# A change to a kernel

A Trainium2 kernel in raw Bass for eight cores. Each change is traced through the code before it is run; then its result is given, and at the end why.

## The inputs

From the reference program:

~~~python
D_MODEL = 1024
BATCH = 8
SEQ = 2048
DEPTH = 2
DEC_BATCH = 1
DEC_SEQ = 16384
CHUNK = 128
D_A = D_MODEL // 2
A_HEAD_DIM = 128
A_HEADS = D_A // A_HEAD_DIM
D_B = D_MODEL // 2
B_GROUP_DIM = 128
B_GROUPS = D_B // B_GROUP_DIM
D_PROJ_AB = 2 * D_A + D_B
D_MIX_AB = D_A + D_B
D_C = D_MODEL
CONV_W = 3
D_FF = ((8 * D_MODEL // 3 + 127) // 128) * 128
N_EVEN = (DEPTH + 1) // 2
N_ODD = DEPTH // 2
EPS = 1e-6
def setup_inputs(seed: int = 0) -> dict:
    key = jax.random.key(seed)
    ks = jax.random.split(key, 20)
    f32 = jnp.float32
    nrm = lambda k, shape, scale: jax.random.normal(k, shape, f32) * scale
    return {
        "x_prompt": jax.random.normal(ks[0], (BATCH, SEQ, D_MODEL), f32),
        "x_sample": jax.random.normal(ks[1], (DEC_BATCH, DEC_SEQ, D_MODEL), f32),
        "norm_mix": 1.0 + nrm(ks[2], (DEPTH, D_MODEL), 0.02),
        "w_in_ab": nrm(ks[3], (N_EVEN, D_MODEL, D_PROJ_AB), D_MODEL ** -0.5),
        "sgu_gain": 1.0 + nrm(ks[4], (N_EVEN, A_HEADS, A_HEAD_DIM), 0.02),
        "w_s": nrm(ks[5], (N_EVEN, A_HEADS, CHUNK, CHUNK), CHUNK ** -0.5),
        "b_s": 1.0 + nrm(ks[6], (N_EVEN, A_HEADS, CHUNK), 0.02),
        "w_out_ab": nrm(ks[7], (N_EVEN, D_MIX_AB, D_MODEL), D_MIX_AB ** -0.5),
        "w_in_c": nrm(ks[8], (N_ODD, D_MODEL, 3 * D_C), D_MODEL ** -0.5),
        "conv_w_c": nrm(ks[9], (N_ODD, CONV_W, D_C), CONV_W ** -0.5),
        "conv_b_c": nrm(ks[10], (N_ODD, D_C), 0.02),
        "w_out_c": nrm(ks[11], (N_ODD, D_C, D_MODEL), D_C ** -0.5),
        "norm_ffn": 1.0 + nrm(ks[12], (DEPTH, D_MODEL), 0.02),
        "w_up": nrm(ks[13], (DEPTH, D_MODEL, 2 * D_FF), D_MODEL ** -0.5),
        "ffn_conv_w": nrm(ks[14], (DEPTH, CONV_W, 2 * D_FF), CONV_W ** -0.5),
        "ffn_conv_b": nrm(ks[15], (DEPTH, 2 * D_FF), 0.02),
        "w_down": nrm(ks[16], (DEPTH, D_FF, D_MODEL), D_FF ** -0.5),
        "final_norm": 1.0 + nrm(ks[17], (D_MODEL,), 0.02),
    }
~~~

## The kernel

This version passes the check below. Parts that the changes do not touch are left out, as marked.

~~~python
import numpy as np
import ml_dtypes
import concourse.bass as bass
import concourse.mybir as mybir
from concourse.bass_utils import run_bass_kernel_spmd
F32 = mybir.dt.float32
BF16 = mybir.dt.bfloat16
AF = mybir.ActivationFunctionType
ALU = mybir.AluOpType
AX = mybir.AxisListType
NPBF = ml_dtypes.bfloat16
D = 1024
# ... lines 13 to 18 left out
TW = 412
# ... lines 20 to 25 left out
HC = 6
EPS = 1e-6
SLABS = ("p", "s")
NST = 3
NBF = 6
# ... lines 31 to 34 left out
for _k in ([("wf", j) for j in range(4)] + [("wv", j) for j in range(4)] + [("wu", j) for j in range(4)]
           + [("wfT", g) for g in range(4)] + [("oab", o) for o in range(8)]
           + [("oc", o) for o in range(8)] + [("cin", j, x) for j in range(8) for x in range(3)]
           + [("up", l, i, x) for l in range(2) for i in range(NFC) for x in range(2)]
           + [("dn", l, g, o) for l in range(2) for g in range(3) for o in range(8)]
           + [("dl", l, h) for l in range(2) for h in range(4)] + [("edg", x) for x in range(2)]):
# ... lines 41 to 51 left out
def build_program():
# ... lines 53 to 73 left out
    XR = nc.alloc_sbuf_tensor("XR", [128, 8 * W], F32)
    HR = nc.alloc_sbuf_tensor("HR", [128, 8 * 2304], BF16)
    BR = nc.alloc_sbuf_tensor("BR", [128, 8 * W], BF16)
    WST = [nc.alloc_sbuf_tensor("WST%d" % i, [128, 1024], F32) for i in range(NST)]
    WBF = [nc.alloc_sbuf_tensor("WBF%d" % i, [128, 1024], BF16) for i in range(NBF)]
    SCR = nc.alloc_sbuf_tensor("SCR", [128, 17408 + 12 * TW], BF16)
# ... lines 80 to 99 left out
    BIG = BR[:, :].rearrange("p (c n) -> p c n", c=8)
# ... lines 101 to 105 left out
    SQ = SCR[:, 17408:17408 + 8 * TW].rearrange("p (c n) -> p c n", c=8)
    RS2 = [f32_of(SCR, 17408 + (8 + 2 * i) * TW, TW) for i in range(2)]
    CG, CV, SG = [[f32_of(SCR, 2 * CW * (3 * x + i), CW) for i in range(3)] for x in range(3)]
    HT = [f32_of(SCR, 18 * CW + 2 * TW * i, TW) for i in range(8 - HC)]
    XA = [f32_of(SCR, 9216 + 2048 * i, 1024) for i in range(2)]
    XH = [SCR[:, 13312 + 1024 * i:14336 + 1024 * i] for i in range(2)]
    ZB = [SCR[:, 15360 + 1024 * i:16384 + 1024 * i] for i in range(2)]
    WVU = SCR[:, 0:8192].rearrange("p (w c n) -> p w c n", w=2, c=8)
    TAB = SCR[:, 8192:16384].rearrange("p (t b k) -> p t b k", t=4, b=4)
    PB = [SCR[:, 8192 + 4096 * i:12288 + 4096 * i].rearrange("p (c r k) -> p c r k", c=8, r=2) for i in range(2)]
    T1 = f32_of(SCR, 16384, 512)
    PP = [SCR[:, 17408 + 2048 * i:19456 + 2048 * i] for i in range(2)]
    LOOP = {"p": (BR, 4 * W), "s": (SCR, 8192)}
# ... lines 119 to 121 left out
    YR = [SCR[:, 2048 * i:2048 * i + 2048].rearrange("p (b k) -> p b k", b=4) for i in range(4)]
# ... lines 123 to 131 left out
    wplan, wat = [], {}
    def plan(key, unit, ncols):
        n = sum(1 for w in wplan if w[3] is not None)
        wat[key] = len(wplan)
        wplan.append((key, UNITS[unit], ncols, None if key[0] in ("wv", "wu", "edg") else n))
# ... lines 137 to 140 left out
    def plan_ffn(s, l):
        for g in range(4):
            for n, i in enumerate(GROUPS[g]):
                for x in range(2):
                    plan(("up", s, l, i, x), ("up", l, i, x), 1024)
                if g and n == 1:
                    for o in range(8):
                        plan(("dn", s, l, g - 1, o), ("dn", l, g - 1, o), 768)
        for h in range(4):
            plan(("dl", s, l, h), ("dl", l, h), 1024)
    FRONT_UNITS = {"p": ("wv", "wu", "wf"), "s": ("wfT", "wv", "wu")}
    for s in SLABS:
# ... lines 153 to 155 left out
        if s == "s":
            for x in range(2):
                plan(("edg", s, x), ("edg", x), 1024)
        plan_lin("oab", s)
        plan_ffn(s, 0)
        for j in range(8):
            for x in range(3):
                plan(("cin", s, j, x), ("cin", j, x), 1024)
        plan_lin("oc", s)
        plan_ffn(s, 1)
    NW = len(wplan)
    by_slot = {w[3]: w[0] for w in wplan if w[3] is not None}
    def wslot(key):
        return WBF[wplan[wat[key]][3] % NBF]
# ... lines 170 to 174 left out
    def first_ups(l):
        f = [("up", l, 0, t) for t in range(3)]
        more = [("up", l, 1, t) for t in range(3)]
        for t in (3, 4):
            more += [("up", l, 0, t), ("up", l, 1, t)]
        return f, more
    def lin_to_norm(c, n, m):
        out = [("lin", (c, 0), o, t) for o in range(8) for t in range(3)]
        out += [("mask", m, 0), ("sq", n, 0)]
        hq = []
        for o in range(8):
            for t in (3, 4):
                out.append(("lin", (c, 1), o, t))
                out += hq[:2 if o < 7 else 4]
                del hq[:2 if o < 7 else 4]
            if o in (0, 3, 6):
                k = o // 3
                out += [("ns", n, k), ("rs", n, k)]
                if k < 2:
                    out.append(("sq", n, k + 1))
                hq = [("h", n, k, ch) for ch in range(8)]
        return out + hq + [("sq", n, 3), ("mask", m, 1)]
    def down_to_norm(l, n, m):
        out = []
        for t in range(5):
            for o in range(8):
                out.append(("lin", ("dl", l), o, t))
# ... lines 202 to 209 left out
            if t < 4:
                out.append(("sq", n, t))
        return out
    def ffn_steps(l, first_done):
        out = []
        for g in range(4):
            for k, i in enumerate(GROUPS[g]):
                out += [("up", l, i, t) for t in range(5) if not (first_done and i < 2)]
                if g and k == 1:
                    out += [("lin", ("dn", l, g - 1), o, t) for o in range(8) for t in range(5)]
        return out
    def with_sq4(x, n):
        k = x.index(("rs", n, 3))
        return x[:k + 1] + [("sq", n, 4)] + x[k + 1:]
# ... lines 224 to 230 left out
        for n, st in enumerate(base):
# ... lines 232 to 235 left out
    def uv_tile(s, T):
        nq = UVT[s][T][1]
        out = [("vv", T, 0)]
        before = T > 0
# ... lines 240 to 243 left out
        if before:
            out.append(("sp", T - 1, pq - 1))
            out += [("gt", T - 1, o) for o in range(4)]
# ... lines 247 to 257 left out
    def uv_end(s):
        T = len(UVT[s]) - 1
        nq = UVT[s][T][1]
        return [("sp", T, nq - 2), ("sp", T, nq - 1)] + [("gt", T, o) for o in range(4)]
    def front_p():
        out = [("sq", 4, 0)] + root(0) + [("sq", 4, 1)] + hs(0) + root(1) + [("sq", 4, 2)] + hs(1)
        out += root(2) + [("sq", 4, 3)] + spread(uv_tile("p", 0), hs(2))
        out += root(3) + [("sq", 4, 4)] + spread(uv_tile("p", 1), hs(3))
# ... lines 266 to 278 left out
    def front_s():
        out = [("wp", g, k) for g in range(4) for k in range(4)]
        for G in range(8):
            for p in range(8):
                j = 8 * G + p
                out.append(("zb", j))
# ... lines 285 to 290 left out
        out += [("sq", 4, 5), ("zp", 7)] + root(5) + [("sq", 4, 0)] + hs(5) + root(0) + [("sq", 4, 1)] + hs(0)
        out += root(1) + [("sq", 4, 2)] + root(2) + [("sq", 4, 3)] + spread(uv_tile("s", 0), hs(1) + hs(2))
        out += root(3) + [("sq", 4, 4)] + spread(uv_tile("s", 1), hs(3))
        out += root(4) + spread(uv_tile("s", 2), hs(4)) + uv_tile("s", 3) + uv_tile("s", 4) + uv_end("s")
        return out + [("hz",)]
    def after_front():
# ... lines 297 to 300 left out
        out += with_sq4(norm_tail([("mc", 0, t) for t in range(3)], [("mc", 0, 3), ("mc", 0, 4)], 0), 0)
        out += [("mc", j, t) for j in range(1, 8) for t in range(5)]
# ... lines 303 to 306 left out
        for t in (3, 4):
            out += [("ns", 3, t), ("rs", 3, t)]
            if t == 3:
                out.append(("sq", 3, 4))
            out += [("h", 3, t, c) for c in range(8)]
        return out
    A_SHARE = {"up": 0.9, "dn": 0.7, "mc": 2.9}
    def with_first_stage(steps):
        def room(st):
            if st[0] == "up" and st[2] >= 2:
                return A_SHARE["up"]
            if st[0] == "lin" and st[1][0] == "dn":
                return A_SHARE["dn"]
            if st[0] == "mc" and st[1] >= 1:
                return A_SHARE["mc"]
# ... lines 322 to 324 left out
        for st in steps:
            out.append(st)
            have += room(st)
            while u < 128 and have >= (u + 0.5) * per:
# ... lines 329 to 337 left out
    every_lin = every("lin")
    every_up = every("up")
    every_mc = every("mc")
    every_ns = every("ns")
    every_vv = every("vv")
    every_gt = every("gt")
# ... lines 344 to 350 left out
    S_pool0 = Sig(nc, "pool_memsets", range(6))
# ... lines 352 to 355 left out
    S_win = [Sig(nc, "weights_in%d" % m, range(m, NW, NST), 16) for m in range(NST)]
    S_wbf = Sig(nc, "weights_cast", [k for k in range(NW) if wplan[k][0][0] != "edg"])
# ... lines 358 to 367 left out
    S_gb = Sig(nc, "gate_bias", every("gt"))
    S_gt = Sig(nc, "gate_done", every("gt"))
# ... lines 370 to 410 left out
    S_hd = Sig(nc, "h_low_chunks", every_ns)
    S_hp = Sig(nc, "h_high_chunks", [k for k in every_ns if k[2] < 5])
    S_hg = Sig(nc, "h_high_gain", [k for k in every("h") if k[3] >= HC and k[2] < 5])
# ... lines 414 to 439 left out
    def last_user(key):
        if key[0] == "wf":
            return S_fm[3, 3]
        if key[0] == "wfT":
            return S_wpm[key[2], 3]
        if key[0] == "up":
            return (S_ug, S_uv)[key[4]][(*key[1:4], 4)]
        if key[0] == "cin":
            return S_qm[(*key[1:3], 4)]
        if key[0] == "dn":
            return S_lm[key[1], key[0:1] + key[2:4], key[4], 4]
        if key[0] == "dl":
            return S_lm[key[1], ("dl", key[2]), 2 * key[3] + 1, 4]
        return S_lm[key[1], (key[0], key[2]), key[3], 2 if key[2] == 0 else 4]
    def lin_weight(s, c, o):
        if c[0] == "dn":
            g = GROUPS[c[2]]
            return ("dn", s, c[1], c[2], o), [(i % 8, slice(k * 128, (k + 1) * 128)) for k, i in enumerate(g)]
        if c[0] == "dl":
            b = 128 * (o % 2)
            return ("dl", s, c[1], o // 2), [(i % 8, slice(k * 256 + b, k * 256 + b + 128)) for k, i in enumerate(GROUPS[3])]
        return (c[0], s, c[1], o), [(k, slice(k * 128, (k + 1) * 128)) for k in range(8)]
    lin_bank = {k: n % 6 for n, k in enumerate(every_lin)}
    def x_ready(s, n, t):
# ... lines 464 to 470 left out
        c = [("oab", 0 if t < 3 else 1), ("dl", 0), ("oc", 0 if t < 3 else 1), ("dl", 1)][m]
# ... lines 472 to 478 left out
    def sp_program(e):
        nxt = {"k": 0}
        def weights_to(k):
            while nxt["k"] <= min(k, NW - 1):
                kk = nxt["k"]
                m = kk % NST
                if kk >= NST:
                    if wplan[kk - NST][0][0] == "edg":
                        e.wait_ge(*S_hd["s", 4, 5])
                    else:
                        e.wait_ge(*S_wbf[kk - NST])
                n = wplan[kk][2]
                e.dma_start(out=WST[m][:, 0:n], in_=wpack[wplan[kk][1], :, 0:n]).then_inc(S_win[m].s, 16)
                nxt["k"] += 1
        def x_tile(s, t):
            t0, tn = TT[t]
            if s == "p":
                lo, hi = max(t0, HALO), min(t0 + tn, HALO + 2048)
                e.dma_start(out=X[:, :, lo:hi], in_=xt[s][:, :, lo - HALO:hi - HALO]).then_inc(S_xin[t].s, 16)
            else:
                e.wait_ge(*S_yst[t]["p"])
                e.dma_start(out=X[:, :, t0:t0 + tn], in_=xt[s][:, :, t0:t0 + tn]).then_inc(S_xin[t].s, 16)
        x_tile("p", 0)
        consts = [(gvec[:, :], gvec_d.rearrange("p a b -> p (a b)")), (gain[:, :], gain_d[:, :]),
                  (T1, wsT_d.rearrange("q h p -> q (h p)")), (bias[:, :], bias_d.rearrange("p a b -> p (a b)")),
                  (ccw[:, :], ccw_d.rearrange("p a b -> p (a b)")), (ccb[:, :], ccb_d[:, :]),
                  (fcw[:, :], fcw_d.rearrange("p l a b -> p (l a b)")), (fcb[:, :], fcb_d.rearrange("p l b -> p (l b)")),
                  (CDt[:, :], CD_d.rearrange("p a b -> p (a b)")), (WAt[:, :], WA_d[:, :]),
                  (maskt["p"][:, :], maskd["p"].rearrange("p c m -> p (c m)")),
                  (maskt["s"][:, :], maskd["s"].rearrange("p c m -> p (c m)"))]
        for dst, src in consts:
            e.dma_start(out=dst, in_=src).then_inc(S_const.s, 16)
        x_tile("p", 1)
        weights_to(2)
        x_tile("p", 2)
        weights_to(wat["wv", "p", 3] + 1)
        x_tile("p", 3)
        weights_to(wat["wu", "p", 3])
        x_tile("p", 4)
        e.dma_start(out=SCR[:, 8192:16384], in_=TAB_d[:, :]).then_inc(S_tab.s, 16)
        weights_to(wat["dl", "p", 1, 3])
        e.wait_ge(*S_uv["p", 1, NFC - 1, 4])
        e.dma_start(out=MB, in_=MB_d[:, :]).then_inc(S_mb.s, 16)
        weights_to(wat["wfT", "s", 3])
        e.wait_ge(*S_lm["p", ("dl", 1), 7, 4])
        e.wait_ge(S_zst[0].s, S_zst[0].end)
        e.wait_ge(S_zst[1].s, S_zst[1].end)
        for j in range(NPAIR):
            if j >= 8:
                e.wait_ge(*S_zbm[j - 4])
            elif j >= 4:
                e.wait_ge(*S_zhm[j - 4])
            e.dma_start(out=ZR[j % 4], in_=Zd[j:j + 65:64, 0:128, :].rearrange("r s c -> s r c")).then_inc(S_z[j % 4].s, 16)
            if j == 6:
                weights_to(wat["wu", "s", 3])
            if j in (16, 24, 32, 40, 48):
                x_tile("s", (j - 16) // 8)
        weights_to(wat["dl", "s", 1, 3])
# ... lines 537 to 542 stand in the diff
            if key is None:
                return
            m, nout = up_no[key], CT[key[3]][2]
            e.wait_ge(*S_cgc[key])
            e.activation(out=SG[m % 3][:, 0:nout], in_=CG[m % 3][:, 0:nout], func=AF.Silu).then_inc(S_sg.s, 1)
            late["silu"] = None
        def square(s, n, t):
            tn = norm_cols(t)
            i = ns_no[s, n, t]
            if i:
                e.wait_ge(*S_nmm[every_ns[i - 1]])
            if t == 5:
                for x in range(2):
                    kk = wat["edg", s, x]
                    e.wait_ge(*S_win[kk % NST][kk])
                    ins = e.activation(out=SQ[:, :, 125 * x:125 * x + 125], in_=edge(x), func=AF.Square)
                ins.then_inc(S_nsq.s, 1)
                return
            e.wait_ge(*x_ready(s, n, t))
            if (s, n, t) == ("p", 4, 0):
                e.wait_ge(*S_pool0[5])
            t0 = TT[t][0]
            e.activation(out=SQ[:, :, 0:tn], in_=X[:, :, t0:t0 + tn], func=AF.Square).then_inc(S_nsq.s, 1)
        def inverse_root(s, n, t):
            tn = norm_cols(t)
            i = ns_no[s, n, t]
            R = RS2[i % 2][:, 0:tn]
            e.wait_ge(*S_nmm[s, n, t])
            if i >= 2:
                e.wait_ge(*S_hd[every_ns[i - 2]])
                if every_ns[i - 2][2] < 5:
                    e.wait_ge(*S_hp[every_ns[i - 2]])
            e.activation(out=R, in_=bank(6, tn), func=AF.Ln, bias=epsT[:, 0:1], scale=float(1.0 / D)).then_inc(S_nln.s, 1)
            e.wait_ge(*S_nln[s, n, t])
            e.activation(out=R, in_=R, func=AF.Exp, scale=-0.5).then_inc(S_nrs.s, 1)
        def up(s, l, i, t):
            key = (s, l, i, t)
            m = up_no[key]
            b, nout = 2 * (m % 3), CT[t][2]
            fw = fcw[:, l * 132:(l + 1) * 132].rearrange("p (a b) -> p a b", a=3)
            fb = fcb[:, l * 44:(l + 1) * 44]
            e.wait_ge(*S_ug[key])
            if m >= 3:
                e.wait_ge(*S_sg[every_up[m - 3]])
            e.activation(out=CG[m % 3][:, 0:nout], in_=PS[:, b * 512 + 1:b * 512 + 1 + nout], func=AF.Identity,
                         bias=fb[:, i:i + 1], scale=fw[:, 1, i:i + 1]).then_inc(S_cga.s, 1)
            silu()
# ... lines 590 to 595 left out
            late["silu"] = key
        def mixer_c(s, j, t):
# ... lines 598 to 603 left out
            e.copy(out=CV[sl][:, 0:hn], in_=bank(b, hn)).then_inc(S_qt.s, 1)
# ... lines 605 to 614 left out
            e.activation(out=VV[s][m % 2], in_=bank(1 + m % 2), func=AF.Gelu_apprx_tanh).then_inc(S_vg.s, 1)
            e.wait_ge(*S_vg[s, T, i])
            if m >= 3:
                e.wait_ge(*S_sp[every_vv[m - 3]])
            e.activation(out=VN[s][m % 3], in_=VV[s][m % 2], func=AF.Square, scale=float(128 ** -0.5)).then_inc(S_vsq.s, 1)
        def u_chunk(s, T, o):
            n = 128 * UVT[s][T][1]
            e.wait_ge(*S_um[s, T, o])
            if T:
                e.wait_ge(*S_gt[s, T - 1, o])
            e.activation(out=UU[s][o][:, 0:n], in_=bank(0, n), func=AF.Gelu_apprx_tanh).then_inc(S_ug0.s, 1)
        def copy_f(nb, q):
            if q >= 2:
                e.wait_ge(*S_fm[nb, q])
                if nb:
                    e.wait_ge(*S_rx[nb - 1, 2 * q - 3])
                else:
                    e.wait_ge(*S_gt["p", 3, q - 2])
                e.copy(out=FC[q - 2], in_=bank(4 * (nb % 2) + q)).then_inc(S_fc.s, 1)
        def radix(nb):
            e.wait_ge(*S_rx[nb, 3])
            e.activation(out=YN[:, nb, :], in_=YR[3][:, nb, :], func=AF.Copy, scale=-1.0).then_inc(S_yn.s, 1)
        def d4(g, b):
            if b % 2 == 0:
                e.wait_ge(*S_dm[g, b])
                if g >= 2:
                    e.wait_ge(*S_cm[g - 2, 3])
                e.copy(out=PP[g % 2][:, 512 * b:512 * b + 512], in_=bank(b)).then_inc(S_dea.s, 1)
        def c4(g, b):
            if b == 0:
                e.wait_ge(*S_cm[g, b])
                e.copy(out=BIG[:, 4 + g, 3:1024:4], in_=PS[:, 2048:2304])
                e.copy(out=BIG[:, 4 + g, 2047:1026:-4], in_=PS[:, 2304:2560]).then_inc(S_cea.s, 1)
            if b == 2:
                e.wait_ge(*S_cm[g, b])
                e.copy(out=BIG[:, 4 + g, 4:2049:4], in_=bank(6)).then_inc(S_cea.s, 1)
        def fold(g, k):
            if k % 2 == 0:
                e.wait_ge(*S_wpm[g, k])
                for x in range(2):
                    c = 2 * k + x
                    ins = e.activation(out=WP[:, c, :, g * 128:(g + 1) * 128], in_=fold_out(g, k, x), func=AF.Copy,
                                       scale=gvec[:, 32 + c:33 + c])
                ins.then_inc(S_wpa.s, 1)
        def stage_b(j):
            if j % 2 == 0:
                G, p = j // 8, j % 8
                e.wait_ge(*S_zbm[j])
                if G >= 2:
                    e.wait_ge(*S_zpm[G - 2, 1])
                e.copy(out=PB[G % 2][:, :, :, 32 * p:32 * p + 32], in_=stage_b_out(j)).then_inc(S_zba.s, 1)
        def halo_b(j):
            if j == 3:
                e.wait_ge(*S_zhm[3])
                e.copy(out=phb[:, :], in_=bank(3, 128)).then_inc(S_zhe.s, 1)
        def halo_p():
            e.wait_ge(*S_hpm[0])
            v = PS[:, 1792:1824].rearrange("p (g j x) -> p g j x", g=4, j=4)
            e.copy(out=BIG[:, 4:8, 2051:2054], in_=v[:, :, 0:3, 0]).then_inc(S_hpe.s, 1)
            e.copy(out=BIG[:, 4:8, 0:3], in_=v[:, :, 3:0:-1, 1]).then_inc(S_hpe.s, 1)
        def stage_p(G):
            e.wait_ge(*S_zpm[G, 0])
            stage_p_evict(e.copy, G, 0).then_inc(S_zpa.s, 1)
        def a_load(u):
            if u < 2:
                e.wait_ge(*S_dm[3, 3])
            else:
                e.wait_ge(*S_an[u - 2])
            e.dma_start(out=XA[u % 2], in_=xas[u]).then_inc(S_xa[u % 2].s, 16)
        def a_square(u):
            if u == 0:
                a_load(0)
                a_load(1)
            e.wait_ge(*S_xa[u % 2][u])
            if u >= 2:
                e.wait_ge(*S_am[u - 2])
            e.activation(out=XH[u % 2], in_=XA[u % 2], func=AF.Square, scale=float(D ** -0.5),
                         accum_out=stat[:, 16 + u % 4:17 + u % 4]).then_inc(S_as.s, 1)
        def stage_a(u):
            e.wait_ge(*S_am[u])
            if u >= 2:
                e.wait_ge(*S_zst[u % 2][u - 2])
            e.copy(out=ZB[u % 2], in_=PS[:, 3072:4096]).then_inc(S_ae.s, 1)
            if u + 2 < 128:
                a_load(u + 2)
            e.wait_ge(*S_ae[u])
            e.dma_start(out=Zd[:, u, :], in_=ZB[u % 2]).then_inc(S_zst[u % 2].s, 16)
# ... lines 702 to 711 stand in the diff
                    square(s, *st[1:])
                elif st[0] == "rs":
                    inverse_root(s, *st[1:])
                elif st[0] == "vv":
                    v_chunk(s, *st[1:])
                elif st[0] == "uu":
                    u_chunk(s, *st[1:])
                elif st[0] == "ff":
                    copy_f(*st[1:])
                elif st[0] == "rx":
                    radix(*st[1:])
                elif st[0] == "d4":
                    d4(*st[1:])
                elif st[0] == "c4":
                    c4(*st[1:])
                elif st[0] == "wp":
                    fold(*st[1:])
                elif st[0] == "zb":
                    stage_b(*st[1:])
                elif st[0] == "zh":
                    halo_b(*st[1:])
                elif st[0] == "zp":
                    stage_p(*st[1:])
                elif st[0] == "hp":
                    halo_p()
                elif st[0] == "asq":
                    a_square(*st[1:])
                elif st[0] == "sa":
                    stage_a(*st[1:])
    def edge(x):
        kk = wat["edg", "s", x]
        return WST[kk % NST][:, 0:1000].rearrange("p (c n) -> p c n", c=8)
    def fold_out(g, k, x):
        b = (4 * g + k) % 6
        return PS[:, b * 512 + 256 * x:b * 512 + 256 * x + 256].rearrange("p (r k) -> p r k", r=2)
    def stage_b_out(j):
        return bank(j % 3).rearrange("p (c r k) -> p c r k", c=8, r=2)
    def stage_p_evict(copy, G, h):
        b = 4 + 2 * (G % 2) + h
        v = bank(b).rearrange("p (g j x k) -> p g k j x", g=2, j=8, x=2)
        dst = BIG[:, 4 + 2 * h:6 + 2 * h, 3:2051].rearrange("p g (k n) -> p g k n", n=128)
        copy(out=dst[:, :, :, 8 * G:8 * G + 8], in_=v[:, :, :, :, 0])
        if G:
            return copy(out=dst[:, :, :, 128 - 8 * G:120 - 8 * G:-1], in_=v[:, :, :, :, 1])
        copy(out=dst[:, :, :, 127:120:-1], in_=v[:, :, :, 1:8, 1])
        return copy(out=dst[:, :, :, 64], in_=v[:, :, :, 0, 1])
    def dve_program(e):
# ... lines 759 to 764 left out
        def mask(s, m, side):
            lo = 0 if side == 0 else W - 3
            c = [("oab", side), ("dl", 0), ("oc", side), ("dl", 1)][m]
# ... lines 768 to 770 left out
        def normed(s, n, t, c):
# ... lines 772 to 775 left out
            if t == 5:
# ... lines 777 to 780 left out
                if c == 7:
                    ins.then_inc(S_hd.s, 1)
                return
            if c >= HC:
# ... lines 785 to 787 left out
            if c == HC - 1:
                ins.then_inc(S_hd.s, 1)
        def up(s, l, i, t):
# ... lines 791 to 859 left out
            e.scalar_tensor_tensor(out=T1[:, 0:n].rearrange("p (q k) -> p q k", q=nq),
                                   in0=bank(GB[o], n).rearrange("p (q k) -> p q k", q=nq), scalar=gain[:, o:o + 1],
                                   in1=bias[:, 128 * o:128 * o + 128].rearrange("p (x k) -> p x k", x=1
                                                                               ).to_broadcast([128, nq, 128]),
                                   op0=ALU.mult, op1=ALU.add).then_inc(S_gb.s, 1)
            e.wait_ge(*S_gb[s, T, o])
            e.tensor_tensor(out=BIG[:, o, lo:hi], in0=T1[:, i0:i0 + hi - lo], in1=UU[s][o][:, i0:i0 + hi - lo],
                            op=ALU.mult).then_inc(S_gt.s, 1)
        def radix(nb):
            b = 4 * (nb % 2)
            y0, y2, yb, yd = [y[:, nb, :] for y in YR]
            e.wait_ge(*S_fc[nb, 2])
            if nb:
                e.wait_ge(*S_rx[nb - 1, 5])
            e.tensor_tensor(out=TA, in0=bank(b), in1=FC[0], op=ALU.add).then_inc(S_rx.s, 1)
            e.tensor_tensor(out=yb, in0=bank(b), in1=FC[0], op=ALU.subtract).then_inc(S_rx.s, 1)
            e.wait_ge(*S_fc[nb, 3])
            e.tensor_tensor(out=TC, in0=bank(b + 1), in1=FC[1], op=ALU.add).then_inc(S_rx.s, 1)
            e.tensor_tensor(out=yd, in0=bank(b + 1), in1=FC[1], op=ALU.subtract).then_inc(S_rx.s, 1)
            e.wait_ge(*S_rx[nb, 2])
            e.tensor_tensor(out=y0, in0=TA, in1=TC, op=ALU.add).then_inc(S_rx.s, 1)
            e.tensor_tensor(out=y2, in0=TA, in1=TC, op=ALU.subtract).then_inc(S_rx.s, 1)
        def d4(g, b):
            if b % 2 == 1:
                e.wait_ge(*S_dm[g, b])
                if g >= 2:
                    e.wait_ge(*S_cm[g - 2, 3])
                e.tensor_copy(out=PP[g % 2][:, 512 * b:512 * b + 512], in_=bank(b)).then_inc(S_ded.s, 1)
        def c4(g, b):
            if b == 1:
                e.wait_ge(*S_cm[g, b])
                e.tensor_copy(out=BIG[:, 4 + g, 5:1026:4], in_=PS[:, 2560:2816])
                e.tensor_copy(out=BIG[:, 4 + g, 2049:1028:-4], in_=PS[:, 2816:3072]).then_inc(S_ced.s, 1)
            if b == 3:
                e.wait_ge(*S_cm[g, b])
                e.tensor_copy(out=BIG[:, 4 + g, 2050:5:-4], in_=bank(7)).then_inc(S_ced.s, 1)
        def fold(g, k):
            if k % 2 == 1:
                e.wait_ge(*S_wpm[g, k])
                for x in range(2):
                    c = 2 * k + x
                    ins = e.tensor_scalar(out=WP[:, c, :, g * 128:(g + 1) * 128], in0=fold_out(g, k, x),
                                          scalar1=gvec[:, 32 + c:33 + c], scalar2=None, op0=ALU.mult)
                ins.then_inc(S_wpd.s, 1)
        def stage_b(j):
            if j % 2 == 1:
                G, p = j // 8, j % 8
                e.wait_ge(*S_zbm[j])
                if G >= 2:
                    e.wait_ge(*S_zpm[G - 2, 1])
                e.tensor_copy(out=PB[G % 2][:, :, :, 32 * p:32 * p + 32], in_=stage_b_out(j)).then_inc(S_zbd.s, 1)
        def stage_p(G):
            e.wait_ge(*S_zpm[G, 1])
            stage_p_evict(e.tensor_copy, G, 1).then_inc(S_zpd.s, 1)
        e.wait_ge(S_const.s, S_const.end)
        e.tensor_copy(out=wsT[:, :], in_=T1).then_inc(S_wsT.s, 1)
        e.wait_ge(*S_pool0[5])
        for s in SLABS:
            for st in STEPS[s]:
                if st[0] in ("gt", "sp") and late["v"] is not None:
                    v_scale(*late["v"])
                if st[0] == "up":
                    up(s, *st[1:])
                elif st[0] == "lin":
                    linear(s, *st[1:])
                elif st[0] == "mc":
                    mixer_c(s, *st[1:])
                elif st[0] == "h":
                    normed(s, *st[1:])
                elif st[0] == "mask":
                    mask(s, *st[1:])
                elif st[0] == "vv":
                    v_chunk(s, *st[1:])
                elif st[0] == "gt":
                    gate(s, *st[1:])
                elif st[0] == "rx":
                    radix(*st[1:])
                elif st[0] == "d4":
                    d4(*st[1:])
                elif st[0] == "c4":
                    c4(*st[1:])
                elif st[0] == "wp":
                    fold(*st[1:])
                elif st[0] == "zb":
                    stage_b(*st[1:])
                elif st[0] == "zp":
                    stage_p(*st[1:])
    GB = (3, 4, 5, 7)
    def gain_tile(s, n, c):
        if n < 4:
            return HT[c - HC]
        last = wplan[wat["wf" if s == "p" else "wfT", s, 3]][3]
        return WBF[(last + 1 + c - HC) % NBF][:, 0:2 * TW].bitcast(F32)
    def norm_out(n, t, c):
        t0, tn = TT[t]
        if n == 3:
# ... lines 956 to 992 stand in the diff
            if s == "p":
                e.wait_ge(*S_fm[3, 3])
            e.memset(H[:, :, 0:1], 0.0).then_inc(S_hz.s, 1)
            e.memset(H[:, :, 2055:2056], 0.0).then_inc(S_hz.s, 1)
        def normed(s, n, t, c):
            if c < HC or t == 5:
                return
            t0, tn = TT[t]
            key = (s, n, t, c)
            e.wait_ge(*x_ready(s, n, t))
            tmp = gain_tile(s, n, c)[:, 0:tn]
            e.tensor_scalar(out=tmp, in0=X[:, c, t0:t0 + tn], scalar1=gvec[:, n * 8 + c:n * 8 + c + 1],
                            scalar2=None, op0=ALU.mult).then_inc(S_hg.s, 1)
            e.wait_ge(*S_hg[key])
            e.wait_ge(*S_nrs[s, n, t])
            ins = e.tensor_tensor(out=norm_out(n, t, c), in0=tmp,
                                  in1=RS2[ns_no[s, n, t] % 2][:, 0:tn], op=ALU.mult)
            if c == 7:
                ins.then_inc(S_hp.s, 1)
        def store(s, t):
            t0, tn = TT[t]
            lo, hi = max(t0, HALO), min(t0 + tn, HALO + 2048)
            e.wait_ge(*S_hd[s, 3, t])
            e.wait_ge(*S_hp[s, 3, t])
            e.dma_start(out=yout[s][:, :, lo - HALO:hi - HALO], in_=X[:, :, lo:hi]).then_inc(S_yst[t].s, 16)
        def gated(s, l, i, t):
            key = (s, l, i, t)
            m = up_no[key]
            h0, hn, nout = CT[t]
            if t == 0 and i >= 8:
                e.wait_ge(*S_lm[s, ("dn", l, (i - 8) // 6), 7, 4])
            e.wait_ge(*S_sg[key])
            e.wait_ge(*S_cvc[key])
            e.tensor_tensor(out=BIG[:, i % 8, h0:h0 + nout], in0=SG[m % 3][:, 0:nout], in1=CV[m % 3][:, 0:nout],
                            op=ALU.mult).then_inc(S_gm.s, 1)
        def v_chunk(s, T, i):
            m = vv_no[s, T, i]
            ms, rs = stat[:, 4 * (m % 2):4 * (m % 2) + 4], stat[:, 8 + 4 * (m % 2):12 + 4 * (m % 2)]
            e.wait_ge(*S_vms[s, T, i])
            if m >= 2:
                e.wait_ge(*S_vn[every_vv[m - 2]])
            e.tensor_scalar(out=rs, in0=ms, scalar1=EPS, scalar2=None, op0=ALU.add).then_inc(S_vep.s, 1)
            e.wait_ge(*S_vep[s, T, i])
            e.tensor_tensor(out=rs, in0=rs, in1=halfT[:, 0:4], op=ALU.pow).then_inc(S_vrs.s, 1)
        def a_norm(u):
            ms, rs = stat[:, 16 + u % 4:17 + u % 4], stat[:, 20 + u % 4:21 + u % 4]
            e.wait_ge(*S_as[u])
            e.tensor_scalar(out=rs, in0=ms, scalar1=EPS, scalar2=None, op0=ALU.add).then_inc(S_aep.s, 1)
            e.wait_ge(*S_aep[u])
            e.tensor_tensor(out=rs, in0=rs, in1=halfT[:, 0:1], op=ALU.pow).then_inc(S_ars.s, 1)
            e.wait_ge(*S_ars[u])
            e.tensor_scalar(out=XH[u % 2], in0=XA[u % 2], scalar1=rs, scalar2=None, op0=ALU.mult).then_inc(S_an.s, 1)
        def ff_halo():
            e.wait_ge(*S_dm[3, 3])
            e.memset(BIG[:, 4:8, 0:3], 0.0).then_inc(S_bz.s, 1)
            e.memset(BIG[:, 4:8, 2051:2054], 0.0).then_inc(S_bz.s, 1)
        e.memset(X[:, :, 0:3], 0.0).then_inc(S_pool0.s, 1)
        e.memset(X[:, :, 2051:2054], 0.0).then_inc(S_pool0.s, 1)
        e.memset(onesb[:, :], 1.0).then_inc(S_pool0.s, 1)
        e.memset(epsT[:, :], EPS).then_inc(S_pool0.s, 1)
# ... lines 1053 to 1074 stand in the diff
                    edges(s)
                elif st[0] == "asq":
                    a_norm(*st[1:])
    def pe_program(e):
        bank_free = {b: S_pool0[5] for b in range(8)}
        def linear(s, c, o, t):
            key = (s, c, o, t)
            t0, tn = TT[t]
            b = lin_bank[key]
            wkey, rows = lin_weight(s, c, o)
            e.wait_ge(*S_wbf[wat[wkey]])
            e.wait_ge(*bank_free[b])
            if c[0] in ("dn", "dl") and o == 0 and t == 0:
                e.wait_ge(*S_gm[s, c[1], GROUPS[3 if c[0] == "dl" else c[2]][-1], 4])
            if c == ("oab", 0) and o == 0 and t == 0:
                e.wait_ge(*S_gt[s, len(UVT[s]) - 1, 3])
                if s == "p":
                    e.wait_ge(*S_cea[3, 2])
                    e.wait_ge(*S_ced[3, 3])
                    e.wait_ge(*S_bz[1])
                else:
                    e.wait_ge(*S_zpa[7])
                    e.wait_ge(*S_zpd[7])
                    e.wait_ge(*S_hpe[1])
            if c == ("oc", 0) and o == 0 and t == 0:
                e.wait_ge(*S_qo[s, 7, 4])
            for j, (r, w) in enumerate(rows):
                ins = e.matmul(bank(b, tn), lhsT=wslot(wkey)[:, w], rhs=BIG[:, r, t0:t0 + tn],
                               start=(j == 0), stop=(j == len(rows) - 1))
            ins.then_inc(S_lm.s, 1)
            bank_free[b] = S_le[key]
        def norm_sum(s, n, t):
            tn = norm_cols(t)
            e.wait_ge(*S_nsq[s, n, t])
            e.wait_ge(*bank_free[6])
            for c in range(8):
                ins = e.matmul(bank(6, tn), lhsT=onesb[:, :], rhs=SQ[:, c, 0:tn], start=(c == 0), stop=(c == 7))
            ins.then_inc(S_nmm.s, 1)
            bank_free[6] = S_nln[s, n, t]
        def h_ready(s, n, t):
            e.wait_ge(*S_hd[s, n, t])
            e.wait_ge(*S_hp[s, n, t])
            if t == 0 and n == 1:
                e.wait_ge(*S_hz[s, 1])
        def up(s, l, i, t):
            key = (s, l, i, t)
# ... lines 1121 to 1123 left out
            for x, done in ((0, S_ug), (1, S_uv)):
                b = 2 * (up_no[key] % 3) + x
                wkey = ("up", s, l, i, x)
                e.wait_ge(*S_wbf[wat[wkey]])
# ... lines 1128 to 1133 left out
        def mixer_c(s, j, t):
# ... lines 1135 to 1138 left out
            for x, (lo, n) in enumerate([(h0, hn), (h0, hn), (h0 + 1, nout)]):
                b = 3 * (mc_no[key] % 2) + x
                wkey = ("cin", s, j, x)
                e.wait_ge(*S_wbf[wat[wkey]])
# ... lines 1143 to 1149 left out
        def v_chunk(s, T, i):
# ... lines 1151 to 1153 left out
            if i == 0:
                for t in range(UVN[s][T] + 1):
                    h_ready(s, 4, t)
                if s == "s":
                    e.wait_ge(*S_hd[s, 4, 5])
                e.wait_ge(*S_wbf[wat["wu", s, 3]])
# ... lines 1160 to 1185 left out
        def project_f(nb, q):
# ... lines 1187 to 1189 left out
            for c in range(8):
                key = ("wf", "p", c // 2)
                if nb == 0 and q == 0:
                    e.wait_ge(*S_wbf[wat[key]])
# ... lines 1194 to 1237 left out
        def fold(g, k):
            b = (4 * g + k) % 6
            e.wait_ge(*S_wbf[wat["wfT", "s", g]])
            e.wait_ge(*bank_free[b])
            for x in range(2):
                c = 2 * k + x
                ins = e.matmul(PS[:, b * 512 + 256 * x:b * 512 + 256 * x + 256],
                               lhsT=wslot(("wfT", "s", g))[:, c * 128:(c + 1) * 128], rhs=CDt[:, 0:256], start=True, stop=True)
# ... lines 1246 to 1300 left out
        e.wait_ge(*S_pool0[5])
        for s in SLABS:
            for st in STEPS[s]:
                if st[0] == "up":
                    up(s, *st[1:])
                elif st[0] == "lin":
                    linear(s, *st[1:])
                elif st[0] == "mc":
# ... lines 1309 to 1317 left out
                elif st[0] == "gt":
# ... lines 1319 to 1325 left out
                elif st[0] == "wp":
                    fold(*st[1:])
                elif st[0] == "zb":
# ... lines 1329 to 1364 left out
def _mb(core):
# ... lines 1366 to 1369 left out
    def put(dst, j, x, k):
        a = 2 * np.pi * np.mod(s1 * np.mod(k, S_S), S_S) / S_S
        cos, sin = np.cos(a) / np.sqrt(float(S_S)), np.sin(a) / np.sqrt(float(S_S))
        if j == 0:
            dst[:, x, 0, x], dst[:, x, 1, x] = cos, sin
        else:
            sg = 1.0 if x == 0 else -1.0
            dst[:, 0, 0, x], dst[:, 0, 1, x] = cos, sin
            dst[:, 1, 0, x], dst[:, 1, 1, x] = -sg * sin, sg * cos
# ... lines 1379 to 1390 left out
def _pack(w_in_ab, w_out_ab, w_in_c, w_out_c, w_up, w_down):
# ... lines 1392 to 1395 left out
    for j in range(4):
        rows = w_in_ab[256 * j:256 * j + 256]
        put(("wu", j), rows[:, 0:512])
        put(("wv", j), rows[:, 512:1024])
        put(("wf", j), rows[:, 1024:1536])
        put(("wfT", j), np.ascontiguousarray(w_in_ab[:, 1024 + 128 * j:1152 + 128 * j].T))
    for j in range(8):
        put(("oab", j), w_out_ab[:, 128 * j:128 * j + 128])
        put(("oc", j), w_out_c[:, 128 * j:128 * j + 128])
        for x, lo in enumerate((1024, 2048, 0)):
            put(("cin", j, x), w_in_c[:, lo + 128 * j:lo + 128 * j + 128])
    for l in range(2):
        for i in range(NFC):
            for x in range(2):
                put(("up", l, i, x), w_up[l][:, x * DFF + 128 * i:x * DFF + 128 * i + 128])
        for g in range(3):
            rows = w_down[l][GROUPS[g][0] * 128:(GROUPS[g][-1] + 1) * 128]
            for o in range(8):
                put(("dn", l, g, o), rows[:, 128 * o:128 * o + 128])
        rows = w_down[l][GROUPS[3][0] * 128:(GROUPS[3][-1] + 1) * 128]
        for h in range(4):
            put(("dl", l, h), rows[:, 256 * h:256 * h + 256])
    return out
_CACHE = {}
def kernel(x_prompt, x_sample, norm_mix, w_in_ab, sgu_gain, w_s, b_s, w_out_ab,
           w_in_c, conv_w_c, conv_b_c, w_out_c, norm_ffn, w_up, ffn_conv_w, ffn_conv_b, w_down, final_norm):
    f32 = np.float32
    A = lambda a: np.ascontiguousarray(np.asarray(a, dtype=f32))
# ... lines 1424 to 1429 left out
    wp = _pack(A(w_in_ab)[0], A(w_out_ab)[0], A(w_in_c)[0], A(w_out_c)[0], A(w_up), A(w_down))
# ... lines 1431 to 1446 left out
    for j in range(NCORE):
# ... lines 1448 to 1451 left out
        wj = wp.copy()
        for x, lo in enumerate((0, 2179)):
            wj[UNITS["edg", x], :, 0:1000] = chunks(ext[lo:lo + 125]).reshape(128, 1000)
# ... lines 1455 to 1469 left out
~~~

## The check

Each version is built for the chip and then run in the instruction-level simulator with its race detector on. The run must end, and the outputs must be finite and agree with the reference within bounds. A version can fail by a data race, a semaphore race, a deadlock, NaN or inf, wrong values, a read of memory that it has not written, or a refusal by the build. The simulator fills memory that was never written with NaN and refuses most reads of bytes that still belong to an earlier tile.

## Change 1, to the kernel above

~~~diff
--- before.py
+++ after.py
@@ -537,6 +537,37 @@
         for t in range(5):
             e.wait_ge(S_yst[t].s, S_yst[t].end)
     def act_program(e):
+        nxt = {"k": 0}
+        def cast_to(k):
+            while nxt["k"] <= min(k, NW - 1):
+                kk = nxt["k"]
+                key, unit, n, slot = wplan[kk]
+                nxt["k"] += 1
+                if key[0] == "edg":
+                    continue
+                e.wait_ge(*S_win[kk % NST][kk])
+                if key[0] in ("wv", "wu"):
+                    w = 0 if key[0] == "wv" else 1
+                    dst = SCR[:, 4096 * w + 1024 * key[2]:4096 * w + 1024 * key[2] + 1024]
+                else:
+                    if slot >= NBF:
+                        e.wait_ge(*last_user(by_slot[slot - NBF]))
+                    dst = WBF[slot % NBF][:, 0:n]
+                e.copy(out=dst, in_=WST[kk % NST][:, 0:n]).then_inc(S_wbf.s, 1)
+        def casts(s, st):
+            if st[0] == "lin":
+                c, o, t = st[1:]
+                if c[0] == "dl":
+                    if o == 0 and t == 0:
+                        cast_to(wat[lin_weight(s, c, o)[0]] + 5)
+                elif t == 0 or (t == 3 and c[0] != "dn" and c[1] == 1):
+                    cast_to(wat[lin_weight(s, c, o)[0]] + 5)
+            elif st[0] == "up" and st[3] == 0:
+                cast_to(wat["up", s, st[1], st[2], 0] + (3 if st[2] < 2 else 5))
+            elif st[0] == "mc" and st[2] == 0:
+                cast_to(wat["cin", s, st[1], 0] + (2 if st[1] == 0 else 5))
+            elif st[0] == "mc" and st[1] == 0 and st[2] == 2:
+                cast_to(wat["cin", s, 0, 0] + 5)
         late = {"silu": None}
         def silu():
             key = late["silu"]
@@ -702,10 +733,19 @@
         e.wait_ge(S_const.s, S_const.end)
         for s in SLABS:
             for st in STEPS[s]:
+                if st[0] == "lin":
+                    silu()
+                casts(s, st)
+                if st == ("sq", 4, 2) and s == "p":
+                    cast_to(wat["wu", "p", 3])
+                elif st[0] == "gt" and s == "p" and st[1] == 2:
+                    cast_to(wat["wf", "p", st[2]])
+                elif st[0] == "wp" and st[2] == 0:
+                    cast_to(wat["wfT", "s", st[1]])
+                elif st == ("zb", 12):
+                    cast_to(wat["wu", "s", 3])
                 if st[0] == "up":
                     up(s, *st[1:])
-                elif st[0] == "lin":
-                    silu()
                 elif st[0] == "mc":
                     mixer_c(s, *st[1:])
                 elif st[0] == "sq":
@@ -956,37 +996,6 @@
             return X[:, c, t0:t0 + tn]
         return H0[:, c, E0 + t0:E0 + t0 + tn] if n == 4 else H[:, c, 1 + t0:1 + t0 + tn]
     def pool_program(e):
-        nxt = {"k": 0}
-        def cast_to(k):
-            while nxt["k"] <= min(k, NW - 1):
-                kk = nxt["k"]
-                key, unit, n, slot = wplan[kk]
-                nxt["k"] += 1
-                if key[0] == "edg":
-                    continue
-                e.wait_ge(*S_win[kk % NST][kk])
-                if key[0] in ("wv", "wu"):
-                    w = 0 if key[0] == "wv" else 1
-                    dst = SCR[:, 4096 * w + 1024 * key[2]:4096 * w + 1024 * key[2] + 1024]
-                else:
-                    if slot >= NBF:
-                        e.wait_ge(*last_user(by_slot[slot - NBF]))
-                    dst = WBF[slot % NBF][:, 0:n]
-                e.tensor_copy(out=dst, in_=WST[kk % NST][:, 0:n]).then_inc(S_wbf.s, 1)
-        def casts(s, st):
-            if st[0] == "lin":
-                c, o, t = st[1:]
-                if c[0] == "dl":
-                    if o == 0 and t == 0:
-                        cast_to(wat[lin_weight(s, c, o)[0]] + 5)
-                elif t == 0 or (t == 3 and c[0] != "dn" and c[1] == 1):
-                    cast_to(wat[lin_weight(s, c, o)[0]] + 5)
-            elif st[0] == "up" and st[3] == 0:
-                cast_to(wat["up", s, st[1], st[2], 0] + (3 if st[2] < 2 else 5))
-            elif st[0] == "mc" and st[2] == 0:
-                cast_to(wat["cin", s, st[1], 0] + (2 if st[1] == 0 else 5))
-            elif st[0] == "mc" and st[1] == 0 and st[2] == 2:
-                cast_to(wat["cin", s, 0, 0] + 5)
         def edges(s):
             e.wait_ge(*S_vm[s, len(UVT[s]) - 1, UVT[s][-1][1] - 1])
             e.wait_ge(*S_um[s, len(UVT[s]) - 1, 3])
@@ -1053,22 +1062,16 @@
         e.memset(halfT[:, :], -0.5).then_inc(S_pool0.s, 1)
         e.memset(BIG[:, 0:4, :], 0.0).then_inc(S_pool0.s, 1)
         e.wait_ge(S_const.s, S_const.end)
-        cast_to(wat["wu", "p", 3])
         for s in SLABS:
             for st in STEPS[s]:
-                casts(s, st)
                 if st[0] == "up":
                     gated(s, *st[1:])
                 elif st[0] == "h":
                     normed(s, *st[1:])
                     if st[1] == 3 and st[3] == 7:
                         store(s, st[2])
-                        if s == "p" and st[2] == 4:
-                            cast_to(wat["wu", "s", 3])
                 elif st[0] == "vv":
                     v_chunk(s, *st[1:])
-                elif st[0] == "gt" and s == "p" and st[1] == 2:
-                    cast_to(wat["wf", "p", st[2]])
                 elif st[0] == "bz":
                     ff_halo()
                 elif st[0] == "hz":
~~~

### Trace

1. The diff, hunk by hunk.
 - Hunk 1 (act_program head): adds `cast_to` and `casts`. They read `WST[kk % NST]`, write `WBF[slot % NBF]` or `SCR[:, 0:8192]`, wait on `S_win` and `last_user`, and increment `S_wbf` from `e.copy`.
 - Hunk 2 (ACT step loop): `silu()` now runs ahead of the chain on every "lin". `casts(s, st)` follows, with explicit casts at `("sq", 4, 2)` of slab p, at `gt` with T=2 of slab p, at `wp` with k=0, and at `("zb", 12)`.
 - Hunk 3 (pool_program head): removes the same two functions, which used `e.tensor_copy`.
 - Hunk 4 (Pool loop): removes the early `cast_to(wat["wu", "p", 3])`, the call to `casts`, the cast to `wat["wu", "s", 3]` after the last p store, and the wf casts.

2. Operand legality. `e.copy(out=dst, in_=WST[kk % NST][:, 0:n])` reads fp32 from SBUF and writes bf16 to SBUF on ScalarE. The Trainium skill lists a plain copy among ScalarE's operations and gives that engine an SBUF read and write port. No PSUM is involved and no allocation changes. This closes.

3. First casts in slab p. Does the ACT order starve SP? SP issues `x_tile("p", 0)`, the constants, `x_tile("p", 1)`, `weights_to(2)`, `x_tile("p", 2)`, then `weights_to(wat["wv", "p", 3] + 1)`, which is index 4. Index 3 waits for `S_wbf[0]`. ACT first does sq of tiles 0 and 1, whose X loads are already issued, and then casts 0 to 7 at `("sq", 4, 2)`. Casts 0 to 2 need loads 0 to 2, already issued. Each cast then frees the next load, and SP passes `x_tile("p", 3)`, which has no wait in slab p. This closes.

4. Gain tile against cast. For n=4 in slab p, `gain_tile` returns WBF[4] and WBF[5], because wf takes slots 0 to 3. The first two oab weights take slots 4 and 5, and `if slot >= NBF` skips their wait. Formerly both ran on Pool. Can ACT now overwrite a tile that Pool still uses? Slots 4 and 5 are first cast at the first oab `lin` step or later. By then ACT has passed front-end work fed by PE matmuls, and `h_ready` on PE waits `S_hp[s, n, t]`, which Pool raises on the chunk-7 multiply that reads the tile. ACT's waits on those matmuls carry the order. It closes as far as the printed lines go.

5. Steady up casts. At `up(i, 0)`, `cast_to(... + 5)` reaches x=1 of chunk i+2. Six slots earlier is x=1 of chunk i-1, so the wait is `S_uv[..., i-1, 4]`, raised by a PE step earlier in the list. ACT still owes the late silu of (i-1, 4). That PE matmul needs its banks from three ups back, whose evictions do not need the owed silu. This closes.

6. Steady dn casts. At the second chunk of a group the plan holds i0 (2), i1 (2), dn0 to dn7. At `lin` dn o=0 the cast reaches dn5, whose slot predecessor is i1 x=1, already an earlier PE step. At o=3 it reaches relative index 12, and its predecessor is dn2 at t=4. PE's first dn matmul needs `S_gm` of the previous group, whose silus are done; the last owed silu is also issued ahead of the cast. This closes.

7. The dl, cin and wfT casts. `lin` dl at o=0, t=0 reaches two entries past dl3. For l=1 of slab p those are wfT0 and wfT1, displacing the last up's two weights. SP loads wfT after `S_uv["p", 1, NFC - 1, 4]`, an earlier step. wfT3's load waits for `S_wbf` of wfT0, cast here. wfT2 and wfT3 are cast at `("wp", 2, 0)` and `("wp", 3, 0)`, displacing dl0 and dl1. In after_front, `mc(0, 0)` reaches cin0 x=2, displacing dl0, whose lin steps run before that norm's tail. All close.

8. Slab s front weights. `FRONT_UNITS` gives the order wfT0–3, wv0–3, wu0–3. Which cast reaches wv0 first? The dl step stops at wfT1 and the `wp` steps stop at wfT3. `casts` acts only on lin, up and mc, none of which appears among these front steps. The only printed call that reaches wv0 in time is `elif st == ("zb", 12): cast_to(wat["wu", "s", 3])`. The removed Pool call ran after the last p store, with no dependence on zb 7 or any later zb step.

9. SP at the same place. The ZR loop issues j=0 to 6. After the load for j=6 it runs `if j == 6: weights_to(wat["wu", "s", 3])`. With NST=3:
 - wv0 waits for the cast of wfT1, done at the dl step;
 - wv1 waits for wfT2 and wv2 for wfT3, both done in the wp steps;
 - wv3 executes `e.wait_ge(*S_wbf[kk - NST])`, which is the cast of wv0.
 SP is one in-order stream, so the ZR load for j=7 and all later ones stay unissued until wv0 is cast.

10. Can ACT reach `("zb", 12)` first? `front_s` appends `("zb", j)` in ascending j. ACT's `stage_b` handles even j with `e.wait_ge(*S_zbm[j])`. Trips j=0, 2, 4 and 6 use loads that SP has issued. At j=8 ACT waits for `S_zbm[8]`. PE's stage B body is left out, but its input is the `ZR` ring: SP waits `S_zbm[j - 4]` (`S_zhm[j - 4]` for j=4 to 7) before refilling `ZR[j % 4]` and signals `S_z[j % 4]` per load. Product 8 needs the second refill of ZR[0], and product 7, earlier in PE's stream, needs load 7. Neither has been issued.

11. The cycle. ACT at zb 8 waits for PE's product 8; PE waits for load 7 or 8; SP stands at wv3 waiting for the cast of wv0; that cast lies on ACT at zb 12, behind zb 8 and zb 10. Could another increment satisfy SP? `S_wbf` is now incremented only by ACT's `cast_to`, in plan order, so none can. In the version before, Pool cast wv0 without waiting for product 7 or any later zb product, which let SP leave the j=6 block. The Trainium skill says engines run their own streams and meet only through semaphores, and it names an unsatisfiable set of waits as a cause of hangs. No timing opens this cycle.

12. Remaining places. The wv and wu casts write SCR 0:8192, which slab p's YR and the CG/CV/SG tiles also used; those users precede slab s, and the cast lies past the hang. Pool loses no wait that other code needs: `S_wbf` still has one producer and its key list is unchanged.

13. Weighing. Races around the gain tiles and the moved producer close in steps 4 to 7. The fault met first is certain on every schedule: SP's weight loads at j=6 need a cast placed at zb 12, which needs ZR loads SP has not issued. The run is forecast to stop in slab s with SP, ACT and PE waiting on one another.

Verdict before the run: it deadlocks (chance of passing: 4 in 100).

### Result

The version failed with a data race.

~~~text
RaceCondition: Single-core race (core 0)
READ(XR) without proper synchronization with prior op WRITE(XR) which is Pool instruction #5, but this READ is only synchronized with Pool instructions through #4.
Prior Instruction I-15232 :  PL Memset out=[dt.float32@XR_set:[[16432, 128], [2054, 8], [1, 3]]] mode=Const constant=0  update:S[pool_memsets]++1
Current Instruction I-15240 :  PL TensorScalarPtr out=[dt.float32@WBF4_set:[[512, 128], [1, 412]]] in=[dt.float32@XR_set+12324:[[16432, 128], [1, 412]], dt.float32@gvec_s_set+38:[[40, 128], [1, 1]]] op0=AluOpType.mult reverse0=False op1=AluOpType.bypass reverse1=False apply_transpose=False is_tensor_scalar_addr=False is_scalar_tensor_tensor=False is_tensor_tensor_scan=False negate_second_output=False  update:S[h_high_gain]++1
~~~

## Trying a fix

The Pool read is `normed` for slab p, n=4, t=0, c=6: XR offset 12324 is 6*2054 and gvec 38 is 4*8+6. Pool instruction #5 is its own memset of `X[:, :, 0:3]`; this read is ordered only through #4. Before, Pool's `cast_to` waited for load 3, which SP issued after `S_wbf[0]`, so the memsets had landed. Moving `cast_to` off Pool removed that. Pool needs `S_pool0[5]`, covering all six memsets. The same loss recurs later: wfT2 was cast after Pool's last p norm, holding back reuse of HT's SCR bytes; likely HT reaches into PB. An ACT wait before wfT2 passes this order to PE and DVE. Steps 8 to 11 also hold: the cast at zb 12 must precede anything needing ZR load 7, hence zb 7.

~~~diff
--- before.py
+++ after.py
@@ -742,6 +742,8 @@
                     cast_to(wat["wf", "p", st[2]])
                 elif st[0] == "wp" and st[2] == 0:
+                    if st[1] == 2:
+                        e.wait_ge(*S_hp["p", 3, 4])
                     cast_to(wat["wfT", "s", st[1]])
-                elif st == ("zb", 12):
+                elif st == ("zb", 7):
                     cast_to(wat["wu", "s", 3])
                 if st[0] == "up":
@@ -1062,4 +1064,5 @@
         e.memset(halfT[:, :], -0.5).then_inc(S_pool0.s, 1)
         e.memset(BIG[:, 0:4, :], 0.0).then_inc(S_pool0.s, 1)
+        e.wait_ge(*S_pool0[5])
         e.wait_ge(S_const.s, S_const.end)
         for s in SLABS:
~~~

Pool's own wait covers the halo, `halfT` and `BIG` memsets. The `S_hp` wait is met by norm steps already behind ACT, so it adds no cycle. At zb 7 ACT has evicted product 6, so SP has issued ZR load 6 and can load wv0 to wv2; each cast then frees the next load. The remaining risk is another order that Pool's casts carried into left-out lines. Chance of passing: 77 in 100.

The patched version passed the check.

The pass confirms that the patched version has no reported race or deadlock; it was not run on a chip. The `S_pool0[5]` wait cures the reported fault and covers more memsets than this read needs: the one in the message is the first of the six. The `S_hp` and zb 7 hunks were not tested alone, and the zb 7 hunk rests on PE's stage B, whose body is left out. That HT reaches PB is a guess: the value of CW is in a left-out line.

## Why change 1 failed

The checker wants a wait or an explicit drain even between two instructions of Pool when they touch the same bytes and one of them writes; the failing message applies that rule. Before the change a round trip through SP's load queue gave Pool this order. The `S_nrs` wait, which reaches `S_pool0[5]` through ACT, stands after the first multiply and came too late. The added wait on the last of Pool's six memsets stands before that multiply and puts a semaphore in place of the lost round trip.

On a chip both operands start at partition 0, so the same Q7 core serves the same partitions, and the Trainium skill calls each Q7 strict FIFO, warning only of different cores. That points to a checker-only objection (not run).

The trace in hindsight. Step 12 failed: "Pool loses no wait that other code needs". Only the producer of `S_wbf` was examined; the removed `S_win` waits were not followed back to Pool's memsets. No step visited the multiply in Pool's `normed` that reads X. ACT's square, PE and DVE each wait on `S_pool0[5]`; Pool prints no such wait, which showed the gap.

Step 12 also closed the rest of SCR too lightly: it did not ask what held back reuse of Pool's `HT` bytes once wfT2 and wfT3 were cast on ACT.

The deadlock of steps 8 to 11 follows from the printed waits if PE's left-out stage B reads the `ZR` loads in order, as step 10 takes it to. It is likely real, but was not run to: the race is met near the start, so step 13's "The fault met first" is false. Its "Races around the gain tiles and the moved producer close" is false too: the read that failed is the multiply that fills gain tile WBF[4], and the moved casts had ordered it. The patched version moves the cast to `("zb", 7)`, reachable with loads 0 to 6.

To carry over. When instructions move off an engine, follow each wait that goes with them back to every access that it ordered, through DMA queues and back to the engine's own earlier writes, and check that the later accesses of those bytes are still ordered by another wait.
